# A change to a kernel

A Trainium2 kernel in Tile. Each change is traced through the code before it is run; then its result is given, and at the end why.

## The inputs

From the reference program:

~~~python
D_MODEL = 1024
BATCH = 1
SEQ = 1024
DEPTH = 1
GRID_W = 64
CTX_LEN = 256
HEAD_DIM = 64
N_Q_HEADS = 8
N_KV_HEADS = 2
GROUP = N_Q_HEADS // N_KV_HEADS
WINDOW = 128
BLOCK = 128
ROPE_THETA = 10000.0
N_FOURIER_GROUPS = 4
FOURIER_GROUP_CH = 128
FOURIER_W = N_FOURIER_GROUPS * FOURIER_GROUP_CH
Q_W = N_Q_HEADS * HEAD_DIM
KV_W = N_KV_HEADS * HEAD_DIM
IN_W = Q_W + 2 * KV_W + FOURIER_W + 2 * D_MODEL
D_FF = 2816
CONV_WIDTH = 3
EPS = 1e-6
NEG = -1e30
kernel_name = "hybrid_swa_fnet_convffn_dit_block"
_drawn_inputs = setup_inputs
def setup_inputs(seed: int = 0) -> dict:
    key = jax.random.key(seed)
    ks = jax.random.split(key, 19)
    f32 = jnp.float32
    D = D_MODEL
    def nrm(k, shape, s):
        return jax.random.normal(k, shape, f32) * s
    return {
        'x': nrm(ks[0], (BATCH, SEQ, D), 1.0),
        'c': nrm(ks[1], (BATCH, D), 1.0),
        'ctx': nrm(ks[2], (BATCH, CTX_LEN, D), 1.0),
        'c_ctx': nrm(ks[3], (D,), 1.0),
        'w_mod': nrm(ks[4], (DEPTH, D, 6 * D), 0.5 * D ** -0.5),
        'b_mod': nrm(ks[5], (DEPTH, 6 * D), 0.01),
        'g_pre1': 1.0 + nrm(ks[6], (DEPTH, D), 0.05),
        'g_post1': 1.0 + nrm(ks[7], (DEPTH, D), 0.05),
        'g_pre2': 1.0 + nrm(ks[8], (DEPTH, D), 0.05),
        'g_post2': 1.0 + nrm(ks[9], (DEPTH, D), 0.05),
        'w_in': nrm(ks[10], (DEPTH, D, IN_W), D ** -0.5),
        'sink': nrm(ks[11], (DEPTH, N_Q_HEADS), 0.5),
        'w_pa': nrm(ks[12], (DEPTH, Q_W, D), Q_W ** -0.5),
        'w_pf': nrm(ks[13], (DEPTH, FOURIER_W, D), FOURIER_W ** -0.5),
        'w_out': nrm(ks[14], (DEPTH, D, D), D ** -0.5),
        'w_up': nrm(ks[15], (DEPTH, D, 2 * D_FF), D ** -0.5),
        'conv_w': nrm(ks[16], (DEPTH, CONV_WIDTH, D_FF), CONV_WIDTH ** -0.5),
        'conv_b': nrm(ks[17], (DEPTH, D_FF), 0.01),
        'w_down': nrm(ks[18], (DEPTH, D_FF, D), D_FF ** -0.5),
    }
def setup_inputs(seed=0):
    import zlib
    import numpy as np
    out = dict(_drawn_inputs(seed))
    spreads = {}
    factors = {'b_mod': 3.678,
     'g_pre1': 3.364,
     'g_post1': 3.702,
     'g_pre2': 2.998,
     'g_post2': 3.798,
     'sink': 64.0,
     'conv_b': 28.297}
    for name, (base, spread) in spreads.items():
        noise = np.random.default_rng([zlib.crc32(name.encode()), seed]).standard_normal(out[name].shape)
        drawn = base * np.exp(spread * noise) if base else spread * noise
        out[name] = __import__('jax').numpy.asarray(drawn.astype(out[name].dtype))
    for name, factor in factors.items():
        out[name] = (out[name] * factor).astype(out[name].dtype)
    return out
~~~

## The kernel

This version passes the check below. Parts that the changes do not touch are left out, as marked.

~~~python
import math
from contextlib import ExitStack
import numpy as np
import concourse.bass as bass
import concourse.tile as tile
from concourse import mybir
from concourse._compat import with_exitstack
F = mybir.dt.float32
R = mybir.dt.float32r
AF = mybir.ActivationFunctionType
ALU = mybir.AluOpType
AX = mybir.AxisListType
P = 128
D = 1024
S = 1024
L = 256
NT = S // P
KT = D // P
NH, NKV, HD, GRP = 8, 2, 64, 4
FF = 2816
NF = FF // P
EPS = 1e-6
SCALE = HD ** -0.5
Q0, K0, V0, F0, GA0, GF0 = 0, 512, 640, 768, 1280, 2304
NEG = -1e30
VC, VCC, VG1, VG2, VSH1, VSC1, VSH2, VSC2, VCB, VCW = 0, 8, 16, 24, 32, 40, 48, 56, 64, 86
VROWS = VCW + 3 * NF
def fbits(ap):
    return ap.bitcast(F)
@with_exitstack
def block_kernel(ctx: ExitStack, tc: tile.TileContext, t: dict, out: bass.AP, dbg: dict):
    nc = tc.nc
    PSUM = bass.MemoryType.PSUM
    def pool(name, bufs=1, side=None, space=None):
        kw = {}
        if side:
            kw["side"] = side
        if space:
            kw["space"] = space
        return tc.alloc_tile_pool(name=name, bufs=bufs, reuse_waits="tile", **kw) if space != bass.MemoryType.DRAM else tc.alloc_tile_pool(name=name, bufs=bufs, space=space)
# ... lines 41 to 43 left out
    def dscr(name, shape, dtype=F):
        return dram.tile(shape, dtype, tag=name, name=name)
    def s(name, dtype=F):
        return spool.tile([P, 512], dtype, tag="s", name=name, bufs=40)
    load = nc.sync.dma_start
    store = nc.sync.dma_start
    copy = nc.scalar.copy
    def tt(out, a, b, op, eng=None):
        return (eng or nc.vector).tensor_tensor(out=out, in0=a, in1=b, op=op)
    def add(out, a, b, eng=None):
        return tt(out, a, b, ALU.add, eng)
    def sub(out, a, b, eng=None):
        return tt(out, a, b, ALU.subtract, eng)
    def mul(out, a, b, eng=None):
        return tt(out, a, b, ALU.mult, eng)
    def split(hi, lo, src, hi_eng="act"):
        if hi_eng == "act":
            copy(hi, src)
        else:
            nc.vector.tensor_copy(hi, src)
        sub(lo, src, fbits(hi))
    def mm3(ps, a, b, start, stop):
        (ah, al), (bh, bl) = a, b
        nc.tensor.matmul(ps, ah, bh, start=start, stop=False, skip_group_check=True)
        nc.tensor.matmul(ps, ah, bl, start=False, stop=False, skip_group_check=True)
        nc.tensor.matmul(ps, al, bh, start=False, stop=stop, skip_group_check=True)
    ident = const.tile([P, P], F, name="ident")
    load(out=ident, in_=t["ident"])
    ones = const.tile([P, P], F, name="ones")
    nc.vector.memset(ones, 1.0)
    vec = const.tile([P, VROWS], F, name="vec")
    sv = const.tile([P, 16], F, name="sv")
    ax = const.tile([P, 2, KT], F, name="ax")
    sx = const.tile([P, 2, KT], F, name="sx")
    a2 = const.tile([P, KT], F, name="a2")
    s2 = const.tile([P, KT], F, name="s2")
# ... lines 80 to 87 left out
    def tiny(name, n, bufs=4, dtype=F):
        return small.tile([P, n], dtype, tag=f"ty{n}", name=name, bufs=bufs)
# ... lines 90 to 103 left out
    def transpose8(xn, psf, name):
        res = []
        for kh in range(2):
            pt = psf(f"pt{name}{kh}")
            for k in range(4):
                nc.tensor.transpose(pt[:, k * P:(k + 1) * P], xn[kh][:, k * P:(k + 1) * P], ident)
            res.append(pt)
        return res
    MOV = {"P1": "B11", "P2": "B21", "P3": "B22", "P4": "T4n", "P5": "T1", "P6": "T2", "P7": "T3"}
    OPS = ("B11", "B21", "T2", "T1", "T3", "T4n", "B22")
    def hb_tiles(hp, ops, n, ta="ha", tb="hb"):
        res = {}
        for o in ops:
            a = [hp.tile([P, 3, 512], R, tag=ta, name=f"{o}a{i}", bufs=n) for i in range(2)]
            b = [hp.tile([P, 1, 512], R, tag=tb, name=f"{o}b{i}", bufs=n) for i in range(2)]
            res[o] = list(zip(a, b))
        return res
    def hb_put(hb, o, c, src):
        src = src.rearrange("p (k n) -> p k n", k=4)
        for i, ks in ((0, slice(0, 3)), (1, slice(3, 4))):
            split(*(x[i][:, :, c * P:(c + 1) * P] for x in hb[o]), src[:, ks, :])
    def moving(hb):
        return {o: [[a[:, 0, :], a[:, 1, :], a[:, 2, :], b[:, 0, :]] for a, b in hb[o]] for o in hb}
    def hb_tees(h, c, name):
        sub(h[c, 0], h[c + 4, 0], h[c, 0])
        t2 = s(f"t2{name}{c}")
        sub(t2, h[c + 4, 1], h[c, 0])
        sub(h[c + 4, 0], h[c + 4, 1], h[c + 4, 0], nc.gpsimd)
        return t2
    STA = {"P1": "A11", "P2": "A12", "P3": "S4", "P4": "A22", "P5": "S1", "P6": "S2", "P7": "S3"}
    BANK = {"P1": "X", "P6": "X", "P7": "X", "P4": "X", "P5": "Y", "P3": "Y", "P2": "Z"}
    FIRST = {"P1", "P5", "P2"}
    def wino_items(n, start=()):
        items = list(start)
        for i in range(n + 1):
            for p in ("P1", "P2", "P4", "P3", "P6", "P5", "P7"):
                j = i - 1 if p in ("P4", "P3") else i
                if 0 <= j < n and (j, p) not in items:
                    items.append((j, p))
        return items
    def wino(pairs, items, psf, hooks):
        st = [dict() for _ in pairs]
        def do_load(j):
            ld, _, nm, _, nk = pairs[j]
            q = {k: s(f"{k}_{nm}") for k in ("A11", "A12", "A21", "A22")}
            ld(q)
            st[j].update({k: v[:, :nk * P] for k, v in q.items()})
        def do_add(j):
            d, nm, w = st[j], pairs[j][2], pairs[j][4] * P
            for o in ("S1", "S2", "S3", "S4"):
                d[o] = s(f"{o}_{nm}")[:, :w]
            add(d["S1"], d["A21"], d["A22"], nc.gpsimd)
            sub(d["S2"], d["S1"], d["A11"], nc.gpsimd)
            sub(d["S3"], d["A11"], d["A21"], nc.gpsimd)
            sub(d["S4"], d["A12"], d["S2"], nc.gpsimd)
        def do_conv(j, p):
            nm, w = pairs[j][2], pairs[j][4] * P
            st[j][p] = (s(f"h{p}_{nm}", R)[:, :w], s(f"l{p}_{nm}", R)[:, :w])
            split(*st[j][p], st[j][STA[p]])
        def do_mm(j, p):
            d, (_, _, nm, hb, nk) = st[j], pairs[j]
            b = BANK[p]
            if p in FIRST:
                d[b] = psf(f"{b}_{nm}")
            hi, lo = d[p]
            bh, bl = hb[MOV[p]]
            for k in range(nk):
                mm3(d[b], (hi[:, k * P:(k + 1) * P], lo[:, k * P:(k + 1) * P]), (bh[k], bl[k]),
                    p in FIRST and k == 0, k == nk - 1)
        def do_evac(j, p):
            d, ev, nm = st[j], pairs[j][1], pairs[j][2]
            if p in ("P1", "P6", "P7"):
                d["s" + p] = s(f"sn{p}_{nm}")
                copy(d["s" + p], d["X"])
            q = {"P2": (11, "Z", "sP1"), "P3": (12, "Y", "sP6"), "P4": (21, "X", None), "P7": (22, "Y", "sP7")}.get(p)
            return ev(q[0], d[q[1]], d.get(q[2])) if q else None
        seen = {"l": set(), "a": set()}
        post = {}
        m = len(items)
        def run(k0=-12, k1=m):
            for k in range(k0, k1):
                for h in hooks.get(k, ()):
                    h()
                for ahead, what in ((11, "l"), (5, "a"), (3, "c")):
                    if 0 <= k + ahead < m:
                        j, p = items[k + ahead]
                        if what == "c":
                            do_conv(j, p)
                        elif j not in seen[what]:
                            seen[what].add(j)
                            (do_load if what == "l" else do_add)(j)
                if k >= 0:
                    do_mm(*items[k])
                    with tc.high_priority(offset=300):
                        post[k + 1] = do_evac(*items[k])
                    if post.get(k):
                        post[k]()
            if k1 == m and post.get(m):
                post[m]()
        return run
    psA = pool("psA", 1, space=PSUM)
    def ps(name):
        return psA.tile([P, 512], F, tag="ps", name=name, bufs=8)
    for r0 in range(0, VROWS, P):
        nr = min(P, VROWS - r0)
        vt = s(f"vt{r0}")
        load(out=vt[:nr, :P], in_=t["vecs"][r0:r0 + nr, :])
        pv = ps(f"pv{r0}")
        nc.tensor.transpose(pv[:, :nr], vt[:nr, :P], ident[:nr, :nr])
        copy(vec[:, r0:r0 + nr], pv[:, :nr])
    nc.scalar.activation(out=sv, in_=vec[:, VC:VC + 16], func=AF.Sigmoid)
    mul(sv, sv, vec[:, VC:VC + 16])
    hbp = pool("hb1", 1, side="right")
    hb = hb_tiles(hbp, ("B11", "T1"), 4, "ga", "gb")
    misc = pool("miscW", 1, side="left")
    x_in = t["x"]
    w_mod = t["w_mod"]
    hraw = {}
    def wm_load(k, c0):
        wm = misc.tile([P, 512], F, tag="wm", name=f"wm{c0}_{k}", bufs=6)
        load(out=wm, in_=w_mod[k * P:(k + 1) * P, c0:c0 + 512])
        return wm
    xs, wms = {}, {}
    def x_load(tk):
        xs[tk] = [s(f"x{tk}{i}") for i in range(2)]
        for i in range(2):
            load(out=xs[tk][i], in_=x_in[tk * P:(tk + 1) * P, i * 512:(i + 1) * 512])
    def wm_stage(kh):
        for w in range(2):
            for k in range(KT):
                i = (w * KT + k) % 16
                if i == 15:
                    wms[kh, w, k] = wm_load(k, w * D + kh * 512)
                    continue
                if i % 3 == 0:
                    st_ = hbp.tile([P, 3, 512], F, tag="ha", name=f"ws{kh}{i}", bufs=10)
                wms[kh, w, k] = st_[:, i % 3, :]
                load(out=wms[kh, w, k], in_=w_mod[k * P:(k + 1) * P, w * D + kh * 512:w * D + kh * 512 + 512])
    def x_stage(tk):
        xt = xs[tk]
        ss = tiny(f"ss{tk}", 2, 8)
        for i in range(2):
            nc.scalar.activation(out=ps(f"jx{tk}{i}"), in_=xt[i], func=AF.Square, accum_out=ss[:, i:i + 1])
        r = rstd_of(ss, f"x{tk}")
        nc.vector.tensor_scalar_mul(xt[0], xt[0], r)
        nc.gpsimd.tensor_scalar(out=xt[1], in0=xt[1], scalar1=r, scalar2=1.0, op0=ALU.mult, op1=ALU.mult)
    def affine(out, src, kh, act):
        for k in range(4):
            a, b = ax[:, 0, kh * 4 + k:kh * 4 + k + 1], sx[:, 0, kh * 4 + k:kh * 4 + k + 1]
            o, i = out[:, k * P:(k + 1) * P], src[:, k * P:(k + 1) * P]
            if act:
                nc.scalar.activation(out=o, in_=i, func=AF.Identity, scale=a, bias=b)
            else:
                nc.vector.tensor_scalar(out=o, in0=i, scalar1=a, scalar2=b, op0=ALU.mult, op1=ALU.add)
    def x_turn(tk):
        pt = transpose8(xs[tk], ps, f"x{tk}")
        for i in range(2):
            hraw[tk, i] = s(f"hr{tk}{i}")
        affine(hraw[tk, 0], pt[0], 0, tk % 2 == 0)
        if tk % 2 == 0:
            nc.vector.tensor_copy(hraw[tk, 1], pt[1])
        else:
            copy(hraw[tk, 1], pt[1])
    row = small.tile([2, 2, 512], F, tag="row", name="row", bufs=1)
    mods = {}
    def mod_acc(kh, w):
        acc = ps(f"ad{kh}{w}")
        for k in range(KT):
            nc.tensor.matmul(acc[:2, :], sv[:, k:16:8], wms[kh, w, k], start=k == 0, stop=k == KT - 1)
        mods[kh, w] = acc
    def mod_end(kh):
        for w in range(2):
            nc.vector.tensor_copy(row[:, w, :], mods[kh, w][:2, :])
        pm = ps(f"pm{kh}")
        for w in range(2):
            for k in range(4):
                o = (w * 4 + k) * 2
                nc.tensor.transpose(pm[:, o:o + 2], row[:, w, k * P:(k + 1) * P], ident[:2, :2])
        pmv = pm[:, :16].rearrange("p (w k c) -> p w c k", w=2, k=4)
        ks = slice(kh * 4, kh * 4 + 4)
        for c in range(2):
            add(sx[:, c, ks], pmv[:, 0, c, :], vec[:, VSH1 + kh * 4:VSH1 + kh * 4 + 4])
            add(ax[:, c, ks], pmv[:, 1, c, :], vec[:, VSC1 + kh * 4:VSC1 + kh * 4 + 4])
            nc.vector.scalar_tensor_tensor(out=ax[:, c, ks], in0=ax[:, c, ks], scalar=1.0, in1=vec[:, VG1 + kh * 4:VG1 + kh * 4 + 4],
                                           op0=ALU.add, op1=ALU.mult)
    t2s = {}
    def hb_half0(c):
        sub(hraw[c, 0], hraw[c + 4, 0], hraw[c, 0], nc.gpsimd)
        hb_put(hb, "T1", c, hraw[c, 0])
    def hb_half1():
        def mod(tk):
            affine(hraw[tk, 1], hraw[tk, 1], 1, tk % 4 == 0)
        for c in range(4):
            mod(c)
            hb_put(hb, "B21", c, hraw[c, 1])
        for c in range(4):
            mod(c + 4)
            t2s[c] = s(f"t2a{c}")
            sub(t2s[c], hraw[c + 4, 1], hraw[c, 0])
            hb_put(hb, "T2", c, t2s[c])
        for c in range(4):
            sub(hraw[c + 4, 0], hraw[c + 4, 1], hraw[c + 4, 0], nc.gpsimd)
            hb_put(hb, "T3", c, hraw[c + 4, 0])
        for c in range(4):
            sub(t2s[c], hraw[c, 1], t2s[c], nc.gpsimd)
            hb_put(hb, "T4n", c, t2s[c])
        for c in range(4):
            hb_put(hb, "B22", c, hraw[c + 4, 1])
    w_in = t["w_in"]
    ropet = [[misc.tile([P, 512], F, tag=f"rope{i}{h}", name=f"rope{i}{h}") for h in range(2)] for i in range(2)]
    def rope_load():
        for i in range(2):
            for h in range(2):
                load(out=ropet[i][h], in_=t["rope"][i, :, h * 512:(h + 1) * 512])
    SWAP = [(i + 16) % 32 for i in range(32)]
    def w_quads(w, c1, c2):
        def ld(q):
            for kh in range(2):
                for m, c in ((1, c1), (2, c2)):
                    load(out=q[f"A{m}{kh + 1}"].rearrange("p (k c) -> p k c", k=4),
                         in_=w[kh * 512:(kh + 1) * 512, c:c + P].rearrange("(k p) c -> p k c", p=P))
        return ld
    def raw_evac(post, name):
        def ev(q, pst, sn):
            d = s(f"c{q}_{name}")
            if sn is None:
                copy(d, pst)
            else:
                add(d, pst, sn)
            return lambda: post(q // 10 - 1, q % 10 - 1, d)
        return ev
    def rope_split(src, h, name):
        sh = s(f"sh{name}")
        nc.vector.stream_shuffle(sh, src, SWAP)
        mul(sh, sh, ropet[1][h], nc.gpsimd)
        mul(src, src, ropet[0][h])
        add(src, src, sh, nc.gpsimd)
        hi, lo = s(f"rh{name}", R), s(f"rl{name}", R)
        split(hi, lo, src)
        return hi, lo
    def post_kv(m, h, d):
        if m == 0:
            hi, lo = rope_split(d, h, f"k{h}")
            store(out=kh_d[:, h * 512:(h + 1) * 512], in_=fbits(hi))
            store(out=kl_d[:, h * 512:(h + 1) * 512], in_=fbits(lo))
        else:
            store(out=v_d[:, h * 512:(h + 1) * 512], in_=d)
    def post_q(j):
        def post(m, h, d):
            r = (j + m) * P
            hi, lo = rope_split(d, h, f"q{j + m}{h}")
            store(out=qh_d[r:r + P, h * 512:(h + 1) * 512], in_=fbits(hi))
            store(out=ql_d[r:r + P, h * 512:(h + 1) * 512], in_=fbits(lo))
        return post
    def post_g(j):
        def post(m, h, d):
            nc.scalar.activation(out=d, in_=d, func=AF.Sigmoid)
            store(out=(sga_d, sgf_d)[m][j * P:(j + 1) * P, h * 512:(h + 1) * 512], in_=d)
        return post
    ft = {}
    def post_f(j):
        def post(m, h, d):
            ft[j + m, h] = d
        return post
    mov = moving(hb)
    def w_in_pair(c1, c2, post, nm):
        return (w_quads(w_in, c1, c2), raw_evac(post, nm), nm, mov, 4)
    def g_pair(j):
        return w_in_pair(GA0 + j * P, GF0 + j * P, post_g(j), f"g{j}")
    pairs = [w_in_pair(K0, V0, post_kv, "kv")]
    for j in range(6):
        pairs.append(g_pair(j))
        if j in (1, 3):
            pairs.append(w_in_pair(Q0 + (j - 1) * P, Q0 + j * P, post_q(j - 1), f"q{j - 1}"))
    pairs += [w_in_pair(F0 + j * P, F0 + (j + 1) * P, post_f(j), f"f{j}") for j in (0, 2)]
    pairs += [g_pair(j) for j in (6, 7)]
    items = wino_items(len(pairs), [(0, "P1"), (1, "P1"), (0, "P5"), (1, "P5")])
    hooks = {}
    def at(k, *fns):
        hooks.setdefault(k, []).extend(fns)
    def gate_rows(i, h):
        def done(acc):
            pg = ps(f"pg{i}{h}")
            nc.tensor.matmul(pg, ones, acc, start=True, stop=True)
            bt, gp = s(f"bt{i}{h}"), s(f"gp{i}{h}")
            load(out=bt, in_=t["rows"][2 * i:2 * i + 1, h * 512:(h + 1) * 512].to_broadcast([P, 512]))
            load(out=gp, in_=t["rows"][2 * i + 1:2 * i + 2, h * 512:(h + 1) * 512].to_broadcast([P, 512]))
            add(bt, pg, bt)
            mul(bt, bt, gp, nc.gpsimd)
            store(out=gt_d[i, :, h * 512:(h + 1) * 512], in_=bt)
        return done
    def col_vec(w, h):
        def done(acc):
            pc = ps(f"pc{w}{h}")
            for k in range(4):
                nc.tensor.matmul(pc[:, k:k + 1], acc[:, k * P:(k + 1) * P], ones[:, 0:1], start=True, stop=True)
            ks = slice(h * 4, h * 4 + 4)
            if w == 0:
                add(s2[:, ks], pc[:, :4], vec[:, VSH2 + h * 4:VSH2 + h * 4 + 4])
            else:
                add(a2[:, ks], pc[:, :4], vec[:, VSC2 + h * 4:VSC2 + h * 4 + 4])
                nc.vector.scalar_tensor_tensor(out=a2[:, ks], in0=a2[:, ks], scalar=1.0, in1=vec[:, VG2 + h * 4:VG2 + h * 4 + 4],
                                               op0=ALU.add, op1=ALU.mult)
# ... lines 407 to 412 left out
    def adaln_load(i):
        wmt[i] = wm_load(i % KT, groups[i // KT][0])
    def adaln_step(i):
        g, k = divmod(i, KT)
        if k == 0:
            accs[g] = s(f"acc{g}")
            nc.vector.tensor_scalar_mul(accs[g], wmt[i], sv[:, 0:1])
        else:
            nc.vector.scalar_tensor_tensor(out=accs[g], in0=wmt[i], scalar=sv[:, k:k + 1], in1=accs[g], op0=ALU.mult, op1=ALU.add)
# ... lines 422 to 428 left out
    def ctx_norm(i):
        xt = [s(f"cx{i}{h}") for h in range(2)]
        ss = tiny(f"css{i}", 2, 8)
        for h in range(2):
            load(out=xt[h], in_=t["ctx"][i * P:(i + 1) * P, h * 512:(h + 1) * 512])
            junk = s(f"jc{i}{h}")
            nc.scalar.activation(out=junk, in_=xt[h], func=AF.Square, accum_out=ss[:, h:h + 1])
        r = rstd_of(ss, f"c{i}")
        for h in range(2):
            nc.vector.tensor_scalar_mul(xt[h], xt[h], r)
        cxt[i] = xt
    def ctx_turn(i):
        for kh, pt in enumerate(transpose8(cxt[i], ps, f"c{i}")):
            for k in range(4):
                kk = kh * 4 + k
                if i == 0 and k % 2 == 0:
                    hcr[kk // 2] = s(f"hcr{kk // 2}")
                o = (kk % 2) * L + i * P
                nc.vector.tensor_scalar(out=hcr[kk // 2][:, o:o + P], in0=pt[:, k * P:(k + 1) * P], scalar1=ax[:, 1, kk:kk + 1],
                                        scalar2=sx[:, 1, kk:kk + 1], op0=ALU.mult, op1=ALU.add)
    def ctx_split():
        for j in range(4):
            hc[j] = (s(f"hch{j}", R), s(f"hcl{j}", R))
            split(*hc[j], hcr[j])
    fold = {}
    tu = small.tile([P, 8], F, tag="tu", name="tu")
    tu2 = small.tile([P, 8], F, tag="tu2", name="tu2")
    pt_ = small.tile([P, 16], F, tag="pt_", name="pt_")
    def fold_group(g):
# ... lines 458 to 462 left out
        o = g * 4
        sub(tu[:, g:g + 1], pt_[:, o:o + 1], pt_[:, o + 1:o + 2])
        sub(tu2[:, g:g + 1], pt_[:, o + 2:o + 3], pt_[:, o + 3:o + 4])
        add(tu[:, g:g + 1], tu[:, g:g + 1], tu2[:, g:g + 1])
        nc.vector.tensor_copy(tu[:, 4 + g:5 + g], f1[:, 0:1])
        fe, fo = s(f"fe{g}"), s(f"fo{g}")
        add(fe[:, 1:], f0[:, 1:], f1[:, :0:-1])
        nc.vector.tensor_copy(fe[:, 0:1], f0[:, 0:1])
        sub(fo[:, 1:], f0[:, 1:], f1[:, :0:-1])
        nc.vector.memset(fo[:, 0:1], 0.0)
        fold[g] = (fe, fo)
    NI = len(items)
    at(NI - 13, lambda: ctx_norm(0), lambda: ctx_norm(1))
    for g in range(4):
        at(NI - 10 + 2 * g, lambda g=g: fold_group(g))
    at(NI - 8, lambda: ctx_turn(0))
    at(NI - 6, lambda: ctx_turn(1))
    at(NI - 4, ctx_split)
    run = wino(pairs, items, ps, hooks)
    wm_stage(0)
    for tk in range(4):
        x_load(tk)
    run(-12, -8)
    for tk in range(4, NT):
        x_load(tk)
    wm_stage(1)
    hb.update(hb_tiles(hbp, [o for o in OPS if o not in hb], 10))
    mov.update(moving(hb))
    mod_acc(0, 0)
    mod_acc(0, 1)
    x_stage(0)
    x_stage(1)
    mod_end(0)
    for tk in range(4):
        x_turn(tk)
        hb_put(hb, "B11", tk, hraw[tk, 0])
        x_stage(tk + 2)
        if tk == 1:
            run(-8, -3)
    run(-3, 1)
    for tk in range(4, NT):
        if tk + 2 < NT:
            x_stage(tk + 2)
        x_turn(tk)
        hb_half0(tk - 4)
        if tk == 5:
            run(1, 2)
    mod_acc(1, 0)
    mod_acc(1, 1)
    run(2, 3)
    mod_end(1)
    run(3, 4)
    hb_half1()
    rope_load()
    run(4, len(items))
    misc.release()
    hbp.release()
    mid = pool("mid", 1, side="right")
    def m2(name, dtype=F):
        return mid.tile([P, 512], dtype, tag="m", name=name, bufs=28)
    def mp(name, w, dtype=F):
        return mid.tile([P, 640], dtype, tag="p", name=name, bufs=12)[:, :w]
    def m4(name, dtype=F):
        return mid.tile([P, 1024], dtype, tag="l", name=name, bufs=6)
# ... lines 527 to 538 left out
    load(out=c128[:, :2 * P], in_=t["dftc"])
    alt = s("alt")
    load(out=alt, in_=t["alt"].to_broadcast([P, 512]))
# ... lines 542 to 544 left out
        load(out=wr.rearrange("p (k c) -> p k c", k=2), in_=w_in[j * 256:(j + 1) * 256, K0:K0 + 256].rearrange("(k p) c -> p k c", p=P))
# ... lines 546 to 556 left out
        load(out=fbits(kc[0:64, kv * L:(kv + 1) * L]), in_=fbits(kcs[kv * 64:(kv + 1) * 64, :L]))
        load(out=fbits(kc[64:128, kv * L:(kv + 1) * L]), in_=fbits(kcs[kv * 64:(kv + 1) * 64, L:]))
# ... lines 559 to 561 left out
    def v_stack(i, src):
        pv = ps(f"pvs{i}")
        for k in range(2):
            nc.tensor.transpose(pv[:, k * P:(k + 1) * P], src[:, k * P:(k + 1) * P], ident)
        vt = m2(f"vst{i}", R)
        hi = vt.rearrange("p (b x d) -> p b x d", b=4, x=2)
        pvv = pv[:, :256].rearrange("p (b d) -> p b d", b=4)
        copy(hi[:, :, 0, :], pvv)
        sub(hi[:, :, 1, :], pvv, fbits(hi[:, :, 0, :]))
        vst[2 * i] = (vt, 0)
        vst[2 * i + 1] = (vt, 2 * P)
    vT = [s(f"vT{h}") for h in range(2)]
    for h in range(2):
        load(out=vT[h], in_=v_d[:, h * 512:(h + 1) * 512])
# ... lines 576 to 581 left out
        load(out=fbits(kt_[0:64, :]), in_=kh_d[kv * 64:(kv + 1) * 64, :])
        load(out=fbits(kt_[64:128, :]), in_=kl_d[kv * 64:(kv + 1) * 64, :])
# ... lines 584 to 586 left out
    tuo = small.tile([P, 8], F, tag="tuo", name="tuo")
# ... lines 588 to 591 left out
    def ps1(name, tag="ps", bufs=2):
        return psB.tile([P, 512], F, tag=tag, name=name, bufs=bufs)
    four, chan = {}, {}
    def dft_chan(g):
        chan[g] = []
        for w in range(2):
            pa_ = ps1(f"pab{g}{w}", "pt")
            for j in range(4):
                nc.tensor.matmul(pa_[:, j * P:(j + 1) * P], fold[g][w][:, j * P:(j + 1) * P], c128[:, w * P:(w + 1) * P], start=True, stop=True)
            hi, lo = s(f"abh{g}{w}", R), s(f"abl{g}{w}", R)
            split(hi, lo, pa_)
            chan[g].append((hi, lo))
# ... lines 604 to 617 left out
    mask = miscA.tile([P, 1152], F, tag="mask", name="mask")
    load(out=mask, in_=t["mask"])
    snk = miscA.tile([P, NH], F, tag="snk", name="snk")
    load(out=snk, in_=t["sink"].to_broadcast([P, NH]))
    nsnk = miscA.tile([P, NH], F, tag="nsnk", name="nsnk")
    nc.vector.tensor_scalar_mul(nsnk, snk, -1.0)
    aT = {(kv, h): m4(f"aT{kv}{h}") for kv in range(NKV) for h in range(2)}
    def att_load(b, kv):
        nm = f"{b}{kv}"
        qs = []
        for i, src in enumerate((qh_d, ql_d)):
            q_ = miscA.tile([P, 512], R, tag="q", name=f"qs{nm}{i}", bufs=6)
            for half in range(2):
                load(out=fbits(q_[half * 64:half * 64 + 64, :]).rearrange("p (g q) -> p g q", g=GRP),
                     in_=src[kv * 256:(kv + 1) * 256, b * P:(b + 1) * P].rearrange("(g d) q -> d g q", d=HD))
            qs.append(q_)
        return qs
    class Unit:
        def __init__(self, b, kv):
            self.b, self.kv, self.nm = b, kv, f"{b}{kv}"
            self.k0, self.k1 = max(0, b - 1), min(NT, b + 2)
            self.nl = (self.k1 - self.k0) * P
            self.w = self.nl + L
            mo = P if b == 0 else 0
            self.mk = mask[:, 640:640 + self.w] if b == NT - 1 else mask[:, mo:mo + self.w]
            self.tiles = list(range(self.k0, self.k1)) + [8, 9]
            self.qs = att_load(b, kv)
            self.pt, self.parts = [], {}
        def score(self, g):
# ... lines 647 to 649 left out
            ssc = psB.tile([P, 1024], F, tag="ss", name=f"ss{self.nm}{g}", bufs=2)
# ... lines 651 to 658 left out
        def guard(self):
            hs = slice(self.kv * GRP, self.kv * GRP + GRP)
            self.m = tiny(f"nm{self.nm}", 4, 16)
            nc.vector.scalar_tensor_tensor(out=self.m, in0=self.mx, scalar=-SCALE, in1=nsnk[:, hs], op0=ALU.mult, op1=ALU.min)
            self.es, self.sm = tiny(f"es{self.nm}", 4, 16), tiny(f"sm{self.nm}", 4, 16)
            add(self.es, snk[:, hs], self.m)
            nc.scalar.activation(out=self.es, in_=self.es, func=AF.Exp)
        def exp(self, g):
            nc.scalar.activation(out=self.pt[g], in_=self.pt[g], func=AF.Exp, scale=SCALE, bias=self.m[:, g:g + 1], accum_out=self.sm[:, g:g + 1])
        def norm(self):
            add(self.sm, self.sm, self.es)
            nc.vector.reciprocal(out=self.sm, in_=self.sm)
            for g in range(GRP):
                nc.gpsimd.tensor_scalar(out=self.pt[g], in0=self.pt[g], scalar1=self.sm[:, g:g + 1], scalar2=1.0, op0=ALU.mult, op1=ALU.mult)
        def turn(self, j):
            pp = ps1(f"pp{self.nm}{j}", "pt")
            for g in range(GRP):
                nc.tensor.transpose(pp[:, g * P:(g + 1) * P], self.pt[g][:, j * P:(j + 1) * P], ident)
            self.parts[j] = (m2(f"ph{self.nm}{j}", R), m2(f"pl{self.nm}{j}", R))
            split(*self.parts[j], pp)
        def prod(self, j):
            if j == 0:
                self.po = ps1(f"po{self.nm}")
            n = len(self.tiles)
            vt, off = vst[self.tiles[j]]
            v_ = vt[:, off + self.kv * P:off + (self.kv + 1) * P]
            for i in range(2):
                nc.tensor.matmul(self.po, v_, self.parts[j][i], start=j == 0 and i == 0, stop=j == n - 1 and i == 1, skip_group_check=True)
        def fold(self):
            tp = m2(f"tp{self.nm}")
            copy(tp[64:128, :], self.po[0:64, :])
            a4 = aT[self.kv, self.b // 4].rearrange("p (k n) -> p k n", k=2)
            c0 = (self.b % 4) * P
            for e in range(2):
                add(a4[e * 64:(e + 1) * 64, :, c0:c0 + P],
                    self.po[64:128, :].rearrange("p (k e n) -> p k e n", k=2, e=2)[:, :, e, :],
                    tp[64:128, :].rearrange("p (k e n) -> p k e n", k=2, e=2)[:, :, e, :])
    def merge_w(w, j, nm):
        raw = s(f"w{nm}{j}")
        load(out=raw.rearrange("p (k c) -> p k c", k=4), in_=w[:, j * P:(j + 1) * P].rearrange("(k p) c -> p k c", p=P))
        hi, lo = s(f"wh{nm}{j}", R), s(f"wl{nm}{j}", R)
        split(hi, lo, raw)
        return hi, lo
    pfw, pfs = {}, {}
    def pf_weights(j):
        if j < KT:
            pfw[j] = merge_w(t["w_pf"], j, "pf")
# ... lines 706 to 719 left out
    def att_split(h):
        for kv in range(NKV):
            for k in range(2):
                j = kv * 2 + k
                ah[j, h] = (s(f"ah{j}{h}", R), s(f"al{j}{h}", R))
                split(*ah[j, h], aT[kv, h][:, k * 512:(k + 1) * 512])
# ... lines 726 to 748 left out
    def pf_half(i):
        return lambda part: pf_tile(i // 2, i % 2, part)
    U = [(b, kv) for b in range(NT) for kv in range(NKV)]
    NU = len(U)
    def unit(i):
        if 0 <= i < NU and isinstance(U[i], tuple):
            U[i] = Unit(*U[i])
        return U[i] if 0 <= i < NU else None
# ... lines 757 to 777 left out
    def ps(name):
        return psC.tile([P, 512], F, tag="ps", name=name, bufs=8)
    hbl = pool("hbl", 1, side="left")
    miscO = pool("miscO", 1, side="left")
    G1 = [miscO.tile([P, 512], F, tag=f"G1{h}", name=f"G1{h}") for h in range(2)]
    for h in range(2):
        load(out=G1[h], in_=gt_d[0, :, h * 512:(h + 1) * 512])
    def so(name):
        return miscO.tile([P, 512], F, tag="so", name=name, bufs=9)
    ow = pool("ow", 1, side="right")
    def o2(name, tag, n):
        return ow.tile([P, 512], R, tag=tag, name=name, bufs=n)
    msp, wo, w0s = {}, {}, []
    def wo_load(k, h):
        raw = s(f"wor{k}{h}")
        load(out=raw, in_=t["w_out"][k * P:(k + 1) * P, h * 512:(h + 1) * 512])
        if h == 0:
            if k == 0:
                w0 = [hbl.tile([P, 3, 512], R, tag="ha", name=f"w0a{i}", bufs=4)[:, j, :] for i in range(4) for j in range(3)]
                w0s.extend(w0 + [hbl.tile([P, 1, 512], R, tag="hb", name=f"w0b{i}", bufs=4)[:, 0, :] for i in range(4)])
            wo[k, h] = (w0s[2 * k], w0s[2 * k + 1])
        else:
            wo[k, h] = (o2(f"woh{k}{h}", "w1", 16), o2(f"wol{k}{h}", "w1", 16))
        split(*wo[k, h], raw)
# ... lines 802 to 804 left out
        load(out=sg, in_=sga_d[j * P:(j + 1) * P, h * 512:(h + 1) * 512])
        load(out=mf, in_=mf_d[j * P:(j + 1) * P, h * 512:(h + 1) * 512])
# ... lines 807 to 819 left out
    h2, y0, zn, xr = {}, {}, {}, {}
    ssy = small.tile([P, NT, 2], F, tag="ssy", name="ssy")
    def y_mm(tk, h):
        y = ps(f"y{tk}{h}")
        ts_ = slice((tk % 4) * P, (tk % 4) * P + P)
        for k in range(KT):
            mm3(y, tuple(x[:, ts_] for x in msp[k, tk // 4]), wo[k, h], k == 0, k == KT - 1)
        if h == 1:
            xr[tk] = [so(f"xr{tk}{i}") for i in range(2)]
            for i in range(2):
                load(out=xr[tk][i], in_=x_in[tk * P:(tk + 1) * P, i * 512:(i + 1) * 512])
        nc.scalar.activation(out=so(f"jy{tk}{h}"), in_=y, func=AF.Square, accum_out=ssy[:, tk, h:h + 1])
        return y
    def y_post(tk, y1, last=False):
        xt = xr[tk]
        r = rstd_of(ssy[:, tk, :], f"y{tk}")
        ss2 = tiny(f"zs{tk}", 2, 8)
        zn[tk] = []
        for h, y in ((0, y0[tk]), (1, y1)):
            z = s(f"z{tk}{h}")
            nc.vector.scalar_tensor_tensor(out=z, in0=y, scalar=r, in1=G1[h], op0=ALU.mult, op1=ALU.mult)
            add(xt[h], xt[h], z, None if last else nc.gpsimd)
            store(out=x1_d[tk * P:(tk + 1) * P, h * 512:(h + 1) * 512], in_=xt[h])
            nc.scalar.activation(out=z, in_=xt[h], func=AF.Square, accum_out=ss2[:, h:h + 1])
            zn[tk].append(z)
        r = rstd_of(ss2, f"z{tk}")
        for h in range(2):
            (nc.vector if last else nc.gpsimd).tensor_scalar(out=zn[tk][h], in0=xt[h], scalar1=r, scalar2=1.0, op0=ALU.mult, op1=ALU.mult)
    def y_turn(tk):
        for kh, pt in enumerate(transpose8(zn[tk], ps, f"z{tk}")):
            h2[tk, kh] = s(f"h2{tk}{kh}")
            for k in range(4):
                kk = kh * 4 + k
                if kh == 0:
                    nc.scalar.activation(out=h2[tk, kh][:, k * P:(k + 1) * P], in_=pt[:, k * P:(k + 1) * P], func=AF.Identity,
                                         scale=a2[:, kk:kk + 1], bias=s2[:, kk:kk + 1])
                else:
                    nc.vector.tensor_scalar(out=h2[tk, kh][:, k * P:(k + 1) * P], in0=pt[:, k * P:(k + 1) * P], scalar1=a2[:, kk:kk + 1],
                                            scalar2=s2[:, kk:kk + 1], op0=ALU.mult, op1=ALU.add)
    for tk in range(NT):
# ... lines 860 to 863 left out
    for tk in range(NT):
# ... lines 865 to 879 left out
    HF = NF // 2
    CH = [(c, min(3, HF - c)) for c in range(0, HF, 3)]
    g_d = {(c, kh): dscr(f"g_d{c}{kh}", [nk * P, S]) for c, (_, nk) in enumerate(CH) for kh in range(2)}
    def up_pair(f):
        gt = {}
        def finish():
            u = ubuf[f % 2]
            cw = [vec[:, VCW + w * NF + f:VCW + w * NF + f + 1] for w in range(3)]
            tb = miscF[0].tile([P, S], F, tag="tb", name=f"tb{f}", bufs=2)
            nc.scalar.activation(out=tb, in_=u[:, 1:1025], func=AF.Identity, scale=cw[1], bias=vec[:, VCB + f:VCB + f + 1])
            nc.vector.scalar_tensor_tensor(out=tb, in0=u[:, 0:1024], scalar=cw[0], in1=tb, op0=ALU.mult, op1=ALU.add)
            nc.vector.scalar_tensor_tensor(out=tb, in0=u[:, 2:1026], scalar=cw[2], in1=tb, op0=ALU.mult, op1=ALU.add)
            nc.scalar.activation(out=tb, in_=tb, func=AF.Silu)
            kh, r = divmod(f, HF)
            c = r // 3
            for h in range(2):
                mul(gt[h], gt[h], tb[:, h * 512:(h + 1) * 512])
                store(out=g_d[c, kh][(r % 3) * P:(r % 3 + 1) * P, h * 512:(h + 1) * 512], in_=gt[h])
        def ev(q, pst, sn):
            u = ubuf[f % 2]
            if q == 11:
                add(u[:, 1:513], pst, sn)
            elif q == 22:
                gt[1] = s(f"gg{f}")
                add(gt[1], pst, sn)
            elif q == 21:
                gt[0] = s(f"gf{f}")
                copy(gt[0], pst)
            else:
                add(u[:, 513:1025], pst, sn)
                return finish
# ... lines 911 to 914 left out
    def d_load(c, kh, n):
        k0, nk = CH[c]
        res = []
        for k in range(nk):
            raw = s(f"wd{c}{kh}{n}{k}")
            r = (kh * HF + k0 + k) * P
            load(out=raw, in_=w_down[r:r + P, n * 512:(n + 1) * 512])
            res.append(raw)
        return res
    def d_put(c, o, src):
        slot = (c * 7 + OPS.index(o)) % 9
        parts = []
        for i in range(2):
            if slot < 7:
                hp, n = (hbl, 4) if slot < 2 else (hbp, 10)
                a = hp.tile([P, 3, 512], R, tag="ha", name=f"d{o}{c}{i}", bufs=n)
                parts.append([a[:, k, :] for k in range(3)])
            else:
                hp, n = (hbl, 4) if slot == 7 and i == 0 else (hbp, 10)
                parts.append([hp.tile([P, 1, 512], R, tag="hb", name=f"d{o}{c}{i}{k}", bufs=n)[:, 0, :] for k in range(3)])
# ... lines 935 to 937 left out
    def d_prep(c):
        R_ = {}
        nk = CH[c][1]
        def b11():
            R_[11] = d_load(c, 0, 0)
            d_put(c, "B11", R_[11])
        def b21():
            d_put(c, "B21", d_load(c, 1, 0))
        def tees():
            R_[12] = d_load(c, 0, 1)
            R_[22] = d_load(c, 1, 1)
            for k in range(nk):
                sub(R_[11][k], R_[12][k], R_[11][k], nc.gpsimd)
            R_["T2"] = [s(f"dT2{c}{k}") for k in range(nk)]
            for k in range(nk):
                sub(R_["T2"][k], R_[22][k], R_[11][k])
            for k in range(nk):
                sub(R_[12][k], R_[22][k], R_[12][k], nc.gpsimd)
        def t4():
            r = d_load(c, 1, 0)
            for k in range(nk):
                sub(R_["T2"][k], r[k], R_["T2"][k], nc.gpsimd)
        return [b11, b21, tees, lambda: d_put(c, "T2", R_["T2"]), lambda: d_put(c, "T1", R_[11]), lambda: d_put(c, "T3", R_[12]),
                lambda: (t4(), d_put(c, "T4n", R_["T2"])), lambda: d_put(c, "B22", R_[22])]
    miscD, yd = [], {}
    G2 = []
    ssd = small.tile([P, NT, 2], F, tag="ssd", name="ssd")
    x1t = {}
    def y_tile(i, n):
        if (i * 2 + n) < 5:
            return s(f"yd{i}{n}")
        return miscD[0].tile([P, 512], F, tag="yd", name=f"yd{i}{n}", bufs=11)
    def down_pair(c, m):
        k0, nk = CH[c]
        last = c == len(CH) - 1
        def ld(q):
            for kh in range(2):
                for i in range(2):
                    load(out=q[f"A{i + 1}{kh + 1}"][:, :nk * P].rearrange("p (k c) -> p k c", k=nk),
                         in_=g_d[c, kh][:, (2 * m + i) * P:(2 * m + i + 1) * P].rearrange("(k p) c -> p k c", p=P))
        def finish(i, n):
            y = yd[i, n]
            nc.scalar.activation(out=s(f"jd{i}{n}"), in_=y, func=AF.Square, accum_out=ssd[:, i, n:n + 1])
            if (i, 1 - n) not in x1t:
                for h in range(2):
                    x1t[i, h] = s(f"xf{i}{h}")
                    load(out=x1t[i, h], in_=x1_d[i * P:(i + 1) * P, h * 512:(h + 1) * 512])
                return
            r = rstd_of(ssd[:, i, :], f"d{i}")
            for h in range(2):
                y = yd[i, h]
                nc.vector.scalar_tensor_tensor(out=y, in0=y, scalar=r, in1=G2[h], op0=ALU.mult, op1=ALU.mult)
                add(y, y, x1t[i, h])
                store(out=out[i * P:(i + 1) * P, h * 512:(h + 1) * 512], in_=y)
        def ev(q, pst, sn):
            i, n = 2 * m + q // 10 - 1, q % 10 - 1
            if c == 0:
                yd[i, n] = y_tile(i, n)
                if sn is None:
                    copy(yd[i, n], pst)
                else:
                    add(yd[i, n], pst, sn)
                return None
            y = yd[i, n]
            if sn is None:
                add(y, y, pst)
                return (lambda: finish(i, n)) if last else None
            add(sn, sn, pst)
            def post():
                add(y, y, sn, None if last and m == NT // 2 - 1 else nc.gpsimd)
                if last:
                    finish(i, n)
            return post
        return ev, ld
    pairs = [(w_quads(t["w_up"], f * P, FF + f * P), up_pair(f), f"u{f}", moving(hb), 4) for f in range(NF)]
    for c in range(len(CH)):
        for m in range(NT // 2):
            ev, ld = down_pair(c, m)
            pairs.append((ld, ev, f"d{c}{m}", dmov[c], CH[c][1]))
    items = wino_items(len(pairs), [(0, "P1"), (0, "P2"), (1, "P1"), (1, "P2"), (0, "P6"), (1, "P6"), (0, "P5"), (1, "P5"), (0, "P7"), (1, "P7"),
                                    (0, "P4"), (0, "P3")])
    pos = {it: k for k, it in enumerate(items)}
    hooks = {}
    for c in range(len(CH)):
        jl = NF + 4 * c - 1
        f = d_prep(c)
        if c == 0:
            when = ("P1", "P2", "P2", "P6", "P5", "P7", "P4", "P3")
            when = [pos[jl, p] + 1 for p in when]
        else:
            when = [pos[jl - 1, "P6"], pos[jl - 1, "P7"], pos[jl - 1, "P7"]] + [pos[jl, p] + 1 for p in ("P1", "P2", "P6", "P5", "P7")]
        for k, fn in zip(when, f):
            at(k, fn)
    def swap_misc():
        miscF[0].release()
        miscD.append(pool("miscD", 1, side="left"))
    def load_g2():
        for h in range(2):
            G2.append(s(f"G2{h}"))
            load(out=G2[h], in_=gt_d[1, :, h * 512:(h + 1) * 512])
    at(pos[NF - 1, "P3"] + 2, swap_misc)
    at(pos[NF + 12, "P1"], load_g2)
    run = wino(pairs, items, ps, hooks)
    run(-12, -6)
    y_post(NT - 2, y1[NT - 2])
    y_turn(NT - 3)
    for c in range(4):
        hb_put(hb, "B21", c, h2[c, 1])
    run(-6, 0)
    y_post(NT - 1, y1[NT - 1], last=True)
    miscO.release()
    miscF.append(pool("miscF", 1, side="left"))
    for i in range(2):
        u = miscF[0].tile([P, S + 2], F, tag=f"u{i}", name=f"u{i}")
        nc.vector.memset(u[:, 0:1], 0.0)
        nc.vector.memset(u[:, S + 1:S + 2], 0.0)
        ubuf.append(u)
    run(0, 1)
    y_turn(NT - 2)
    run(1, 3)
    t2 = {}
    for c in range(3):
        t2[c] = hb_tees(h2, c, "f")
        hb_put(hb, "T2", c, t2[c])
    y_turn(NT - 1)
    t2[3] = hb_tees(h2, 3, "f")
    hb_put(hb, "T2", 3, t2[3])
    for c in range(4):
        hb_put(hb, "T1", c, h2[c, 0])
    run(3, 4)
    for c in range(4):
        hb_put(hb, "T3", c, h2[c + 4, 0])
    for c in range(4):
        sub(t2[c], h2[c, 1], t2[c], nc.gpsimd)
        hb_put(hb, "T4n", c, t2[c])
    for c in range(4):
        hb_put(hb, "B22", c, h2[c + 4, 1])
    run(4, len(items))
    miscD[0].release()
    hbl.release()
    hbp.release()
    psC.release()
    small.release()
# ... lines 1081 to 1132 left out
def kernel(**inputs):
    import concourse.bacc as _bacc
    from concourse.bass_utils import run_bass_kernel_spmd as _run
    a = _arrays({k: np.asarray(v) for k, v in inputs.items()})
    nc = _bacc.Bacc("TRN2", target_bir_lowering=False, num_devices=1, dynamic_dma_scratch_size=2048)
    t = {k: nc.dram_tensor(f"in_{k}", v.shape, mybir.dt.from_np(v.dtype), kind="ExternalInput").ap() for k, v in a.items()}
    o = nc.dram_tensor("out_0", (S, D), F, kind="ExternalOutput").ap()
    with tile.TileContext(nc) as tc:
        block_kernel(tc, t, o, {})
    r = _run(nc, [{f"in_{k}": v for k, v in a.items()}], core_ids=[0])
    return r.results[0]["out_0"].reshape(1, S, D)
~~~

## The check

Each version is built for the chip and then run in the instruction-level simulator with its race detector on. The run must end, and the outputs must be finite and agree with the reference within bounds. A version can fail by a data race, a semaphore race, a deadlock, NaN or inf, wrong values, a read of memory that it has not written, or a refusal by the build. The simulator fills memory that was never written with NaN and refuses most reads of bytes that still belong to an earlier tile. Tile gives a tile its slot at its first write; tiles of one tag take their slots in the order in which the code first writes them, while other ready work may be reordered; a deadlock over slots is found when the kernel is built. The race detector takes semaphore waits and drains, with what follows from them, as order. Queue order serves between TensorE's matmuls and transposes, except in the row-tile case below; on another engine it does not order a compute instruction's write after an earlier compute instruction's read, whatever the distance. It also counts as data races, when nothing orders them, two engines on one PSUM bank and 32-partition quadrant, reads included; two matmuls from different row tiles of one tiling mode into one bank and quadrant; and two Pool instructions in which different Q7 cores both read or both write the same 16 partitions, the cores being counted from each operand's start partition. A wait on an engine's compute instruction covers its earlier compute instructions. Most reads of SBUF or PSUM bytes last written under another tensor's name are refused, padding included.

## Change 1, to the kernel above

~~~diff
--- before.py
+++ after.py
@@ -124,12 +124,22 @@
             split(*(x[i][:, :, c * P:(c + 1) * P] for x in hb[o]), src[:, ks, :])
     def moving(hb):
         return {o: [[a[:, 0, :], a[:, 1, :], a[:, 2, :], b[:, 0, :]] for a, b in hb[o]] for o in hb}
-    def hb_tees(h, c, name):
+    def hb_tees(hb, h, c, name):
         sub(h[c, 0], h[c + 4, 0], h[c, 0])
         t2 = s(f"t2{name}{c}")
         sub(t2, h[c + 4, 1], h[c, 0])
         sub(h[c + 4, 0], h[c + 4, 1], h[c + 4, 0], nc.gpsimd)
+        hb_put(hb, "T2", c, t2)
         return t2
+    def hb_rest(hb, h, t2):
+        for c in range(4):
+            hb_put(hb, "T3", c, h[c + 4, 0])
+        for c in range(4):
+            sub(t2[c], h[c, 1], t2[c], nc.gpsimd)
+            hb_put(hb, "T4n", c, t2[c])
+        for c in range(4):
+            hb_put(hb, "B22", c, h[c + 4, 1])
+    START = [(0, "P1"), (1, "P1"), (0, "P2"), (1, "P2"), (0, "P6"), (1, "P6"), (0, "P5"), (1, "P5"), (0, "P7"), (1, "P7"), (0, "P4"), (0, "P3")]
     STA = {"P1": "A11", "P2": "A12", "P3": "S4", "P4": "A22", "P5": "S1", "P6": "S2", "P7": "S3"}
     BANK = {"P1": "X", "P6": "X", "P7": "X", "P4": "X", "P5": "Y", "P3": "Y", "P2": "Z"}
     FIRST = {"P1", "P5", "P2"}
@@ -143,11 +153,12 @@
         return items
     def wino(pairs, items, psf, hooks):
         st = [dict() for _ in pairs]
-        def do_load(j):
+        def do_load(j, keys=("A11", "A21", "A12", "A22")):
             ld, _, nm, _, nk = pairs[j]
-            q = {k: s(f"{k}_{nm}") for k in ("A11", "A12", "A21", "A22")}
-            ld(q)
-            st[j].update({k: v[:, :nk * P] for k, v in q.items()})
+            for k in keys:
+                if k not in st[j]:
+                    st[j][k] = s(f"{k}_{nm}")[:, :nk * P]
+                    ld(k, st[j][k])
         def do_add(j):
             d, nm, w = st[j], pairs[j][2], pairs[j][4] * P
             for o in ("S1", "S2", "S3", "S4"):
@@ -200,7 +211,7 @@
                         post[k]()
             if k1 == m and post.get(m):
                 post[m]()
-        return run
+        return run, do_load
     psA = pool("psA", 1, space=PSUM)
     def ps(name):
         return psA.tile([P, 512], F, tag="ps", name=name, bufs=8)
@@ -261,9 +272,9 @@
             hraw[tk, i] = s(f"hr{tk}{i}")
         affine(hraw[tk, 0], pt[0], 0, tk % 2 == 0)
         if tk % 2 == 0:
-            nc.vector.tensor_copy(hraw[tk, 1], pt[1])
+            (affine(hraw[tk, 1], pt[1], 1, False) if tk >= 4 else nc.vector.tensor_copy(hraw[tk, 1], pt[1]))
         else:
-            copy(hraw[tk, 1], pt[1])
+            (affine(hraw[tk, 1], pt[1], 1, True) if tk >= 4 else copy(hraw[tk, 1], pt[1]))
     row = small.tile([2, 2, 512], F, tag="row", name="row", bufs=1)
     mods = {}
     def mod_acc(kh, w):
@@ -286,29 +297,6 @@
             add(ax[:, c, ks], pmv[:, 1, c, :], vec[:, VSC1 + kh * 4:VSC1 + kh * 4 + 4])
             nc.vector.scalar_tensor_tensor(out=ax[:, c, ks], in0=ax[:, c, ks], scalar=1.0, in1=vec[:, VG1 + kh * 4:VG1 + kh * 4 + 4],
                                            op0=ALU.add, op1=ALU.mult)
-    t2s = {}
-    def hb_half0(c):
-        sub(hraw[c, 0], hraw[c + 4, 0], hraw[c, 0], nc.gpsimd)
-        hb_put(hb, "T1", c, hraw[c, 0])
-    def hb_half1():
-        def mod(tk):
-            affine(hraw[tk, 1], hraw[tk, 1], 1, tk % 4 == 0)
-        for c in range(4):
-            mod(c)
-            hb_put(hb, "B21", c, hraw[c, 1])
-        for c in range(4):
-            mod(c + 4)
-            t2s[c] = s(f"t2a{c}")
-            sub(t2s[c], hraw[c + 4, 1], hraw[c, 0])
-            hb_put(hb, "T2", c, t2s[c])
-        for c in range(4):
-            sub(hraw[c + 4, 0], hraw[c + 4, 1], hraw[c + 4, 0], nc.gpsimd)
-            hb_put(hb, "T3", c, hraw[c + 4, 0])
-        for c in range(4):
-            sub(t2s[c], hraw[c, 1], t2s[c], nc.gpsimd)
-            hb_put(hb, "T4n", c, t2s[c])
-        for c in range(4):
-            hb_put(hb, "B22", c, hraw[c + 4, 1])
     w_in = t["w_in"]
     ropet = [[misc.tile([P, 512], F, tag=f"rope{i}{h}", name=f"rope{i}{h}") for h in range(2)] for i in range(2)]
     def rope_load():
@@ -317,11 +305,10 @@
                 load(out=ropet[i][h], in_=t["rope"][i, :, h * 512:(h + 1) * 512])
     SWAP = [(i + 16) % 32 for i in range(32)]
     def w_quads(w, c1, c2):
-        def ld(q):
-            for kh in range(2):
-                for m, c in ((1, c1), (2, c2)):
-                    load(out=q[f"A{m}{kh + 1}"].rearrange("p (k c) -> p k c", k=4),
-                         in_=w[kh * 512:(kh + 1) * 512, c:c + P].rearrange("(k p) c -> p k c", p=P))
+        def ld(key, q):
+            c, kh = (c1, c2)[int(key[1]) - 1], int(key[2]) - 1
+            load(out=q.rearrange("p (k c) -> p k c", k=4),
+                 in_=w[kh * 512:(kh + 1) * 512, c:c + P].rearrange("(k p) c -> p k c", p=P))
         return ld
     def raw_evac(post, name):
         def ev(q, pst, sn):
@@ -377,7 +364,7 @@
             pairs.append(w_in_pair(Q0 + (j - 1) * P, Q0 + j * P, post_q(j - 1), f"q{j - 1}"))
     pairs += [w_in_pair(F0 + j * P, F0 + (j + 1) * P, post_f(j), f"f{j}") for j in (0, 2)]
     pairs += [g_pair(j) for j in (6, 7)]
-    items = wino_items(len(pairs), [(0, "P1"), (1, "P1"), (0, "P5"), (1, "P5")])
+    items = wino_items(len(pairs), START)
     hooks = {}
     def at(k, *fns):
         hooks.setdefault(k, []).extend(fns)
@@ -478,14 +465,17 @@
     at(NI - 8, lambda: ctx_turn(0))
     at(NI - 6, lambda: ctx_turn(1))
     at(NI - 4, ctx_split)
-    run = wino(pairs, items, ps, hooks)
+    run, pre = wino(pairs, items, ps, hooks)
     wm_stage(0)
     for tk in range(4):
         x_load(tk)
-    run(-12, -8)
+    for j in range(2):
+        pre(j, ("A11",))
+    wm_stage(1)
     for tk in range(4, NT):
         x_load(tk)
-    wm_stage(1)
+    for j in range(2):
+        pre(j)
     hb.update(hb_tiles(hbp, [o for o in OPS if o not in hb], 10))
     mov.update(moving(hb))
     mod_acc(0, 0)
@@ -494,25 +484,37 @@
     x_stage(1)
     mod_end(0)
     for tk in range(4):
+        if tk < 2:
+            x_stage(tk + 2)
         x_turn(tk)
         hb_put(hb, "B11", tk, hraw[tk, 0])
-        x_stage(tk + 2)
-        if tk == 1:
-            run(-8, -3)
-    run(-3, 1)
-    for tk in range(4, NT):
-        if tk + 2 < NT:
-            x_stage(tk + 2)
-        x_turn(tk)
-        hb_half0(tk - 4)
-        if tk == 5:
-            run(1, 2)
+    run(-12, 0)
     mod_acc(1, 0)
+    run(0, 1)
     mod_acc(1, 1)
+    run(1, 2)
+    x_stage(4)
+    x_stage(5)
+    mod_end(1)
+    for c in range(4):
+        affine(hraw[c, 1], hraw[c, 1], 1, c == 0)
+        hb_put(hb, "B21", c, hraw[c, 1])
+    x_stage(6)
+    x_turn(4)
+    x_stage(7)
+    x_turn(5)
     run(2, 3)
-    mod_end(1)
+    t2s = {}
+    for c in range(2):
+        t2s[c] = hb_tees(hb, hraw, c, "a")
+    x_turn(6)
+    x_turn(7)
     run(3, 4)
-    hb_half1()
+    for c in range(2, 4):
+        t2s[c] = hb_tees(hb, hraw, c, "a")
+    for c in range(4):
+        hb_put(hb, "T1", c, hraw[c, 0])
+    hb_rest(hb, hraw, t2s)
     rope_load()
     run(4, len(items))
     misc.release()
@@ -970,11 +972,10 @@
     def down_pair(c, m):
         k0, nk = CH[c]
         last = c == len(CH) - 1
-        def ld(q):
-            for kh in range(2):
-                for i in range(2):
-                    load(out=q[f"A{i + 1}{kh + 1}"][:, :nk * P].rearrange("p (k c) -> p k c", k=nk),
-                         in_=g_d[c, kh][:, (2 * m + i) * P:(2 * m + i + 1) * P].rearrange("(k p) c -> p k c", p=P))
+        def ld(key, q):
+            i, kh = int(key[1]) - 1, int(key[2]) - 1
+            load(out=q.rearrange("p (k c) -> p k c", k=nk),
+                 in_=g_d[c, kh][:, (2 * m + i) * P:(2 * m + i + 1) * P].rearrange("(k p) c -> p k c", p=P))
         def finish(i, n):
             y = yd[i, n]
             nc.scalar.activation(out=s(f"jd{i}{n}"), in_=y, func=AF.Square, accum_out=ssd[:, i, n:n + 1])
@@ -1014,8 +1015,7 @@
         for m in range(NT // 2):
             ev, ld = down_pair(c, m)
             pairs.append((ld, ev, f"d{c}{m}", dmov[c], CH[c][1]))
-    items = wino_items(len(pairs), [(0, "P1"), (0, "P2"), (1, "P1"), (1, "P2"), (0, "P6"), (1, "P6"), (0, "P5"), (1, "P5"), (0, "P7"), (1, "P7"),
-                                    (0, "P4"), (0, "P3")])
+    items = wino_items(len(pairs), START)
     pos = {it: k for k, it in enumerate(items)}
     hooks = {}
     for c in range(len(CH)):
@@ -1037,7 +1037,7 @@
             load(out=G2[h], in_=gt_d[1, :, h * 512:(h + 1) * 512])
     at(pos[NF - 1, "P3"] + 2, swap_misc)
     at(pos[NF + 12, "P1"], load_g2)
-    run = wino(pairs, items, ps, hooks)
+    run, pre = wino(pairs, items, ps, hooks)
     run(-12, -6)
     y_post(NT - 2, y1[NT - 2])
     y_turn(NT - 3)
@@ -1057,21 +1057,13 @@
     run(1, 3)
     t2 = {}
     for c in range(3):
-        t2[c] = hb_tees(h2, c, "f")
-        hb_put(hb, "T2", c, t2[c])
+        t2[c] = hb_tees(hb, h2, c, "f")
     y_turn(NT - 1)
-    t2[3] = hb_tees(h2, 3, "f")
-    hb_put(hb, "T2", 3, t2[3])
+    t2[3] = hb_tees(hb, h2, 3, "f")
     for c in range(4):
         hb_put(hb, "T1", c, h2[c, 0])
     run(3, 4)
-    for c in range(4):
-        hb_put(hb, "T3", c, h2[c + 4, 0])
-    for c in range(4):
-        sub(t2[c], h2[c, 1], t2[c], nc.gpsimd)
-        hb_put(hb, "T4n", c, t2[c])
-    for c in range(4):
-        hb_put(hb, "B22", c, h2[c + 4, 1])
+    hb_rest(hb, h2, t2)
     run(4, len(items))
     miscD[0].release()
     hbl.release()
~~~

### Trace

**Step 1. The hunks in order.**
- `hb_tees` takes `hb` and now also does the T2 `hb_put`. New `hb_rest` writes T3, T4n and B22. `START` is a 12-item list.
- `do_load` takes keys and allocates tag "s" tiles (40 slots) one by one. `wino` also returns `do_load`.
- `x_turn` applies the kh=1 affine for tk >= 4.
- `hb_half0` and `hb_half1` are removed.
- `w_quads` and the down `ld` take one key.
- The first phase's `items` uses `START` instead of four items. The order of stages, loads, `run` calls and `mod_end(1)` is rewritten. `rope_load()` stays just before `run(4, len(items))`.
- The second phase uses `START`, `hb_tees(hb, ...)` and `hb_rest`.

**Step 2. Do the keyed loads fetch the same blocks?** The old code filled `q[f"A{m}{kh + 1}"]` with column c1 for m=1 and c2 for m=2. The new one takes `(c1, c2)[int(key[1]) - 1]` and `int(key[2]) - 1`. Key "A21" gives column c2, kh 0, as before. In the down pair, "A21" gives i=1, kh=0, also as before. The view `s(...)[:, :nk * P]` has width 384 for nk=3 and 256 for nk=2, which suits `k=nk`. The guard `if k not in st[j]` makes the later `do_load` from `run` a no-op for pairs 0 and 1. Closed.

**Step 3. Are the affines and operands ready?** `x_turn(0..3)` leaves half 1 raw; after `mod_end(1)` the loop `affine(hraw[c, 1], hraw[c, 1], 1, c == 0)` finishes it. `x_turn(4..7)` comes after `mod_end(1)`, so `ax[:, 0, 4:8]` and `sx[:, 0, 4:8]` are written. `x_stage`: 0 and 1 precede the loop, 2 and 3 fall at tk=0 and 1, 4 and 5 after `run(1, 2)`, 6 before `x_turn(4)`, 7 before `x_turn(5)`. Each precedes its turn. The affine's operands are one PSUM tensor plus [P,1] scalars, on VectorE or ScalarE, with fp32 output in SBUF, which is legal. Closed.

**Step 4. Does each product have its moving operand?** First-phase items 0 to 3 are (0,P1), (1,P1), (0,P2), (1,P2). `MOV` gives B11, B11, B21, B21. B11 is put for c=0..3 before `run(-12, 0)`. B21 is put before `run(2, 3)`. Item 4, (0,P6), needs T2, complete before `run(4, ...)`. Closed for the matmuls.

**Step 5. Slots of tag "ha" in `hbp`.** Each `wm_stage` creates five [P,3,512] tiles (i = 0, 3, 6, 9, 12), ten over both stages, against bufs=10. The next five operands take ten again, first written by the B21 puts. The last readers of the staged weights are `mod_acc(1, 0)` and `mod_acc(1, 1)`, both earlier in the code and not dependent on B21. No cycle.

**Step 6. Can the 40 slots of tag "s" run out?** Tiles live in code order:
- After both `pre` rounds: 16 x tiles and 8 A tiles, 24. Turns 0 to 3 exchange x for hraw tiles: 24.
- `run(-12, 0)`: the adds for j=0,1 bring eight S tiles, A21 goes: 30. Splits of P1(0), P1(1), P2(0) add two and free one each: 33.
- k=0: the split of P2(1) gives 34, the matmul of (0,P1) frees two, `snP1` adds one: 33.
- k=1: item 12 is (2,P1), so its load adds four: 37. The split of P6(0) peaks at 39 and ends at 38; after the matmul and `snP1`: 37.
- k=2: the split of P6(1) peaks at 39; after the matmul, `c11_kv` and the release of sP1: 36.
- Two T2 tiles: 38. Turns 6 and 7 exchange evenly.
- k=3: the split of P5(0) peaks at 40 and ends at 39, then 37 after the product and evacuation.

The count reaches 40 and does not exceed it in these trips, so no slot deadlock follows up to here.

**Step 7. PSUM.** At k=0..1 the live tiles are X_kv, X_g0 and two `ad1w`. At k=2 and 3, Z_kv and Z_g0 appear and are evacuated at once. `transpose8` takes two. This stays below eight. START/accumulate flags: P1 opens X, P2 opens Z, P5 opens Y, each in its own tile, so no group clears another. Closed.

**Step 8. When do the evacuation callbacks run now?** In the old first phase, items 0 to 3 were P1, P1, P5, P5, for which `do_evac` returns None, so nothing posted before k=4. Now item 2 is (0,P2). At k=2, `q` is `(11, "Z", "sP1")`, and `post[k + 1] = do_evac(*items[k])` stores in `post[3]` the lambda of `raw_evac`: `post(q // 10 - 1, q % 10 - 1, d)`, that is `post_kv(0, 0, d)`.

**Step 9. What does that callback read at k=3?** `run(3, 4)` executes k=3 and reaches `if post.get(k): post[k]()`. With m == 0, `post_kv` calls `rope_split(d, 0, "k0")`, which issues `mul(sh, sh, ropet[1][h], nc.gpsimd)` and `mul(src, src, ropet[0][h])` with h=0. Who has written `ropet[1][0]` and `ropet[0][0]`? Their only writer is `rope_load`, by `load(out=ropet[i][h], ...)`. In the new order its call stands after `run(3, 4)`, the last two `hb_tees`, the T1 puts and `hb_rest`. No printed line calls it earlier, and hooks at k<=3 would be the adaln ones, partly left out; the definition shows only the one visible call.

The tiles come from `misc` under their own tags, so no other tile supplies the bytes. Tile tracks dependences in code order: the later load is a write after this read and cannot serve as its source. The two multiplies therefore read tiles with no earlier write, on every schedule.

**Step 10. Remaining places.** `post[4]`, from item 3 (1,P2), runs in `run(4, ...)` and is `post_g`, which needs no rope. The second phase keeps its previous item order. `hb_tees` plus `hb_rest` there repeat the same statements in the same order; T1 is still put before `run(3, 4)`. Nothing further.

**Step 11. Weighing.** One certain fault stands: the rope tables are read at k=3 of the first phase, before `rope_load()`. It would be met as a read of unwritten memory, rather than first as the NaN it would carry into K. A builder that allocates at first write might object to the tile in another form, which is a lesser possibility. The forecast is a failing read of never-written memory.

Verdict before the run: it reads memory that it has not written, or goes out of bounds (chance of passing: 3 in 100).

### Result

The version read memory that it had not written, or went out of bounds.

~~~text
RuntimeError: Attempt to read data for sbuf tensor rope00_116 (id: 25) accessed memory that's uninitialized
~~~

## Trying a fix

Step 9 found this fault. The message's `rope00_116` is the tile named `rope00`, that is `ropet[0][0]`, which `rope_split` multiplies by at k=3. The suffix 116 and id 25 are the tool's numbering. The tables must be loaded before `run(3, 4)`, where the first `post_kv` runs.

~~~diff
--- before.py
+++ after.py
@@ -510,4 +510,5 @@
     x_turn(6)
     x_turn(7)
+    rope_load()
     run(3, 4)
     for c in range(2, 4):
@@ -516,5 +517,4 @@
         hb_put(hb, "T1", c, hraw[c, 0])
     hb_rest(hb, hraw, t2s)
-    rope_load()
     run(4, len(items))
     misc.release()
~~~

All four rope tiles are now written before the first `post_kv`, and later K and Q callbacks still follow. Each tile has its own tag in `misc`, so the move changes no count of tag "s" and no pool space. The failing version was built and reached the simulator, so its slots did not deadlock, and the four loads wait for no slot. The remaining risk is a second fault in the reordered first phase that this read hid. Chance of passing: 90 in 100.

The patched version passed the check.

The pass confirms the late load as the only fault that the check met, and with it the doubt over "s" slots ends. It proves nothing on a chip, where the patched version was not run. The patch cures the fault. No part of the change is given up; the four rope loads only stand earlier in the code, ahead of `run(3, 4)`, whose printed lines put two K stores and no load on the sync queue. No other place needs mending.

## Why change 1 failed

The rule that decides the case is that most reads of a tile before its first write in program order are refused, those of these two multiplies included. It comes from the check, and the order comes from the code.

Before the change the item list began with P1, P1, P5, P5. `(0, "P2")` was item 4 and its callback ran at k=5, after `rope_load()`. That order protected the same callback.

On a chip (not run) the first half of K would be multiplied by whatever those bytes held, and the later load cannot correct `kh_d` and `kl_d`, so the harm is real by the code.

The trace in hindsight. The forecast of the trace was right, and the cause too. Steps 8 and 9 decided it.

Step 10 is false where it says "The second phase keeps its previous item order". Index 1 was `(0, "P2")` and is now `(1, "P1")`; index 2 was `(1, "P1")` and is now `(0, "P2")`. Nothing follows from it for this result. Step 3 is false in a detail: the affine of `hraw[c, 1]` after `mod_end(1)` reads SBUF, not PSUM; it is legal too.

Step 6 left out the three "s" tiles of `post_kv` at k=3; from its 37 they reach 40 at most. Any "s" tile that left-out hooks take at these k is not counted there. Step 9 guessed at the left-out hooks; the message confirms that none loads `rope00` earlier. The pass of the patched version settles the slot doubt.

To carry over. When a change reorders a software-pipelined item list, recompute at which k each evacuation callback now runs, and check that every table the callback reads is loaded earlier in program order.
